# A change to a kernel

A Trainium2 kernel in Tile for eight cores. Each change is traced through the code before it is run; then its result is given, and at the end why.

## The inputs

From the reference program:

~~~python
D_MODEL = 2048
BATCH = 1
SEQ = 256
DEPTH = 2
N_MIXERS = 2
N_MOBA = (DEPTH + 1) // 2
N_RET = DEPTH // 2
MOBA_HEAD_DIM = 128
MOBA_HEADS = D_MODEL // MOBA_HEAD_DIM
MOBA_BLOCK = 256
MOBA_TOPK = 3
MOBA_Q_CHUNK = 32
ROPE_THETA = 10000.0
RET_HEADS = max(4, D_MODEL // 256)
RET_QK_DIM = D_MODEL // RET_HEADS
RET_V_DIM = 2 * D_MODEL // RET_HEADS
RET_CHUNK = 256
GN_EPS = 1e-5
FFN_DIM = 256 * ((8 * D_MODEL // 3 + 255) // 256)
CONV_WIDTH = 3
LN_EPS = 1e-5
DEEPNORM_ALPHA = (2 * DEPTH) ** 0.25
DEEPNORM_BETA = (8 * DEPTH) ** -0.25
PAD_MULT = math.lcm(MOBA_BLOCK, RET_CHUNK, MOBA_Q_CHUNK)
kernel_name = "moba_retnet_convffn_deepnorm_hybrid"
_drawn_inputs = setup_float32
def setup_float32(seed: int = 0) -> dict:
    key = jax.random.key(0)
    ks = jax.random.split(key, 14)
    D, F = D_MODEL, FFN_DIM
    nrm = lambda k, shape, scale: jax.random.normal(k, shape, jnp.float32) * scale
    return {
        "x": nrm(ks[0], (BATCH, SEQ, D), 1.0),
        "moba_wqkv": nrm(ks[1], (N_MOBA, D, 3 * D), D ** -0.5),
        "moba_wo": nrm(ks[2], (N_MOBA, D, D), D ** -0.5 * DEEPNORM_BETA),
        "ret_wq": nrm(ks[3], (N_RET, D, RET_HEADS * RET_QK_DIM), D ** -0.5),
        "ret_wk": nrm(ks[4], (N_RET, D, RET_HEADS * RET_QK_DIM), D ** -0.5),
        "ret_wv": nrm(ks[5], (N_RET, D, RET_HEADS * RET_V_DIM), D ** -0.5),
        "ret_wg": nrm(ks[6], (N_RET, D, RET_HEADS * RET_V_DIM), D ** -0.5),
        "ret_wo": nrm(ks[7], (N_RET, RET_HEADS * RET_V_DIM, D),
                      (RET_HEADS * RET_V_DIM) ** -0.5 * DEEPNORM_BETA),
        "ffn_w_in": nrm(ks[8], (DEPTH, D, 2 * F), D ** -0.5),
        "ffn_conv_w": nrm(ks[9], (DEPTH, CONV_WIDTH, 2 * F), CONV_WIDTH ** -0.5),
        "ffn_conv_b": nrm(ks[10], (DEPTH, 2 * F), 0.01),
        "ffn_w_out": nrm(ks[11], (DEPTH, F, D), F ** -0.5 * DEEPNORM_BETA),
        "ln_g": 1.0 + nrm(ks[12], (DEPTH, 2, D), 0.02),
        "ln_b": nrm(ks[13], (DEPTH, 2, D), 0.02),
    }
def setup_float32(seed=0):
    import zlib
    import numpy as np
    out = dict(_drawn_inputs(seed))
    spreads = {}
    factors = {'ffn_conv_b': 8.0}
    for name, (base, spread) in spreads.items():
        noise = np.random.default_rng([zlib.crc32(name.encode()), seed]).standard_normal(out[name].shape)
        drawn = base * np.exp(spread * noise) if base else spread * noise
        out[name] = __import__('jax').numpy.asarray(drawn.astype(out[name].dtype))
    for name, factor in factors.items():
        out[name] = (out[name] * factor).astype(out[name].dtype)
    return out
def setup_inputs():
    return {k: jnp.asarray(v).astype(jnp.bfloat16) for k, v in setup_float32(0).items()}
~~~

## The kernel

This version passes the check below.

~~~python
import ml_dtypes
import numpy as np
from concourse import mybir
import concourse.bass as bass
BF = mybir.dt.bfloat16
F32 = mybir.dt.float32
ACTF = mybir.ActivationFunctionType
ALU = mybir.AluOpType
AX = mybir.AxisListType
GROUPS = [list(range(8))]
D = 2048
FFN = 5632
FC = FFN // 8
ALPHA = 4.0 ** 0.25
NEG = -1.0e30
def input_shard_spec():
    s = ("core_a", "core_b", "hbm")
    return {
        "moba_wo": (None, s, None),
        "ret_wq": (None, None, s),
        "ret_wk": (None, None, s),
        "ret_wv": (None, None, s),
        "ret_wg": (None, None, s),
        "ret_wo": (None, s, None),
        "ffn_w_out": (None, s, None),
    }
def _tables():
    pos = np.arange(256, dtype=np.float32)
    invm = np.float32(10000.0) ** (-np.arange(0, 128, 2, dtype=np.float32) / np.float32(128))
    am = (pos[:, None] * invm[None, :]).astype(np.float32).T
    cm, sm = np.cos(am), np.sin(am)
    cos_m = np.concatenate([cm, cm], 0)
    sin_m = np.concatenate([sm, -sm], 0)
    invr = np.float32(10000.0) ** (-np.arange(0, 256, 2, dtype=np.float32) / np.float32(256))
    ar = (pos[:, None] * invr[None, :]).astype(np.float32).T
    rope = np.stack([cos_m, sin_m, np.cos(ar), np.sin(ar)], 1).astype(np.float32)
    i = np.arange(128)
    mask = np.where(i[None, :] <= i[:, None], 0.0, NEG).astype(np.float32)
    tok = (((i[:, None] % 32) // 8) == (np.arange(32)[None, :] // 8)).astype(np.float32) / 2048.0
    blk = ((i[:, None] // 8) == (i[None, :] // 8)).astype(np.float32) / 2048.0
    epsv = np.tile(np.array([[1e-5 * 256]], np.float32), (128, 1))
    misc = np.concatenate([mask, tok, blk, epsv], 1).astype(np.float32)
    sel = (np.arange(136)[None, :] == (i[:, None] % 16) * 8 + 7).astype(np.float32)
    ident = np.concatenate([np.eye(128), sel], 1).astype(ml_dtypes.bfloat16)
    lg = np.log1p(-np.exp2(-5.0 - np.arange(8, dtype=np.float32))).astype(np.float32)
    n = np.arange(256, dtype=np.float32)
    m = np.arange(128, dtype=np.float32)
    diff = n[None, :] - m[:, None]
    dec = np.where(diff[None] >= 0, np.exp(np.maximum(diff, 0.0)[None] * lg[:, None, None]), 0.0)
    dec = (dec / 16.0).astype(np.float32).reshape(8 * 128, 256)
    return rope, misc, dec, ident
def kernel(tc, ins, outs):
    nc = tc.nc
    x = ins["x"]
    out = outs[0]
    rope_np, misc_np, dec_np, id_np = _tables()
    rope_d = nc.inline_tensor(rope_np)
    misc_d = nc.inline_tensor(misc_np)
    dec_d = nc.inline_tensor(dec_np)
    id_d = nc.inline_tensor(id_np)
    pid = nc.sync.partition_id()
    ppid = nc.gpsimd.partition_id()
    sync_dep = mybir.DependencyInfo(mybir.DependencyClass.Sync, mybir.DependencyReason.DATA)
    from contextlib import ExitStack
    es = ExitStack()
    with es:
        cst = es.enter_context(tc.sbuf_pool(name="cst", bufs=1))
        wp = es.enter_context(tc.sbuf_pool(name="wp", bufs=1))
        wk = es.enter_context(tc.sbuf_pool(name="wk", bufs=2))
        ex = es.enter_context(tc.sbuf_pool(name="ex", bufs=2))
        ps1 = es.enter_context(tc.psum_pool(name="ps1", bufs=3))
        ps3 = es.enter_context(tc.psum_pool(name="ps3", bufs=3))
        psm = es.enter_context(tc.psum_pool(name="psm", bufs=2))
        chain = []
        lim = [1100 * 1024]
        def load_small(dst, src, after=None):
            i = nc.gpsimd.dma_start(out=dst, in_=src)
            if after is not None:
                tc.add_manual_dep(i.ins, after.ins.name, sync_dep, reason="dma order")
        def load(dst, src):
            i = nc.sync.dma_start(out=dst, in_=src)
            size = 2
            for n in dst.shape:
                size *= n
            tot = size
            for prev, sz in reversed(chain):
                tot += sz
                if tot > lim[0]:
                    tc.add_manual_dep(i.ins, prev.ins.name, sync_dep, reason="dma throttle")
                    break
            chain.append((i, size))
            return i
        xn = [wp.tile([128, D], BF, name=f"xn{h}", tag="wo", bufs=6) for h in range(2)]
        xT = [ex.tile([128, 16, 128], BF, name=f"xT{h}", tag="b4", bufs=5) for h in range(2)]
        misc = cst.tile([128, 289], F32, name="misc")
        idsel = cst.tile([128, 264], BF, name="idsel")
        ident = idsel[:, 0:128]
        rope = cst.tile([128, 4, 256], F32, name="rope")
        dec = cst.tile([128, 256], F32, name="dec")
        nc.scalar.dma_start(out=idsel[:], in_=id_d[:])
        load(xn[0][:, 0:1024], x[0, 0:128, 0:1024])
        nc.scalar.dma_start(out=misc[:], in_=misc_d[:])
        load(xn[0][:, 1024:2048], x[0, 0:128, 1024:2048])
        def w4(name, tag="w4"):
            return wp.tile([128, 2048], BF, name=name, tag=tag, bufs=12 if tag == "w4" else 6)
        def load_cols(dst, src):
            for c0, c1 in ((0, 1024), (1024, 2048)):
                load(dst[:, c0:c1], src[:, c0:c1])
        def load_rows(ap, name, rows, cols, dyn=None, tag="w4"):
            per = 2048 // cols
            tiles = []
            for k0 in range(0, rows // 128, per):
                t = w4(f"{name}{k0}", tag)
                tv = t[:].rearrange("p (k c) -> p k c", k=per)
                csl = slice(0, cols) if dyn is None else bass.ds(dyn, cols)
                if per > 1:
                    hp = per // 2
                    for j in range(2):
                        r0 = (k0 + j * hp) * 128
                        load(tv[:, j * hp:(j + 1) * hp, :], ap[r0:r0 + hp * 128, csl].rearrange("(k p) c -> p k c", p=128))
                else:
                    load_cols(tv[:, 0, :], ap[k0 * 128:(k0 + 1) * 128, :])
                tiles.append(tv)
            def acc(k, c0, c1):
                return tiles[k // per][:, k % per, c0:c1]
            return acc
        wqkv = ins["moba_wqkv"][0]
        aq = load_rows(wqkv, "mq", D, 256, pid * 256)
        nc.scalar.dma_start(out=rope[:, 0:2, 0:128], in_=rope_d[:, 0:2, 0:128])
        load(xn[1][:, 0:1024], x[0, 128:256, 0:1024])
        load(xn[1][:, 1024:2048], x[0, 128:256, 1024:2048])
        ak = load_rows(wqkv, "mk", D, 256, pid * 256 + 2048)
        av = load_rows(wqkv, "mv", D, 256, pid * 256 + 4096)
        awo = load_rows(ins["moba_wo"][0], "mo", 256, 2048)
        gate = chain[-9][0]
        load_small(rope[:, 0:2, 128:256], rope_d[:, 0:2, 128:256], chain[-16][0])
        hown = []
        for h in range(2):
            t = wk.tile([128, 256], BF, name=f"xo{h}", tag=f"lnhb{h}")
            load_small(t[:], x[0, bass.ds(ppid * 16 + h * 128, 16), :].rearrange("t (c f) -> (t c) f", c=8), gate)
            hown.append(t)
        lnt = {}
        def load_ln(i, j, after=None):
            for nm in ("g", "b"):
                t = cst.tile([128, 256], BF, name=f"ln{nm}{i}{j}", tag=f"ln{nm}", bufs=4)
                src = ins["ln_" + nm][i, j, :].rearrange("(c f) -> c f", c=8).unsqueeze(0).broadcast_to([16, 8, 256])
                load_small(t[:], src, after)
                lnt[(nm, i, j)] = t
        load_ln(0, 0, gate)
        def load_conv(l, after=None):
            st = cst.tile([4, 2, FC], BF, name=f"cst{l}", tag="cstage")
            cw = ins["ffn_conv_w"][l].rearrange("q (g f) -> q g f", g=2)
            cb = ins["ffn_conv_b"][l].rearrange("(g f) -> g f", g=2)
            load_small(st[0:3, :, :], cw[:, :, bass.ds(ppid * FC, FC)], after)
            load_small(st[3:4, :, :], cb[:, bass.ds(ppid * FC, FC)].unsqueeze(0), after)
            return st
        cstage = [load_conv(0, gate), None]
        SPL = [(0, 384), (384, 704)]
        def load_ffn(l):
            wi = ins["ffn_w_in"][l]
            tiles = {}
            for ci, (c0, c1) in enumerate(SPL):
                w = c1 - c0
                for kk in range(0, 16, 4):
                    for gi in range(2):
                        t = wp.tile([128, 4, w], BF, name=f"wi{l}_{ci}_{kk}_{gi}", tag=f"wi{ci}", bufs=8)
                        for q in range(0, 4, 2):
                            r0 = (kk + q) * 128
                            load(t[:, q:q + 2, :], wi[r0:r0 + 256, bass.ds(pid * FC + gi * FFN + c0, w)].rearrange("(k p) c -> p k c", p=128))
                        tiles[(ci, kk // 4, gi)] = t
            return tiles
        padw = {}
        def load_wout(l):
            wo = ins["ffn_w_out"][l]
            ts = {}
            for k in range(6):
                n = 128 if k < 5 else 64
                t = wp.tile([128, 2048], BF, name=f"wo{l}_{k}", tag="wo", bufs=6)
                if n == 128:
                    load_cols(t[:], wo[k * 128:k * 128 + n, :])
                else:
                    padw[l] = t
                    load(t[0:n, :], wo[k * 128:k * 128 + n, :])
                ts[k] = t
            return ts
        lim[0] = 800 * 1024
        wi0 = load_ffn(0)
        lim[0] = 1050 * 1024
        wo0 = load_wout(0)
        lim[0] = 900 * 1024
        rq = load_rows(ins["ret_wq"][0], "rq", D, 256)
        rk = load_rows(ins["ret_wk"][0], "rk", D, 256)
        rv = load_rows(ins["ret_wv"][0], "rv", D, 512)
        rg = load_rows(ins["ret_wg"][0], "rg", D, 512)
        rwo = load_rows(ins["ret_wo"][0], "ro", 512, 2048, tag="wo")
        wi1 = load_ffn(1)
        wo1 = load_wout(1)
        mask = misc[:, 0:128]
        tokm = misc[:, 128:160]
        blk = misc[:, 160:288]
        epsv = misc[:, 288:289]
        nhalf = cst.tile([128, 1], F32, name="nhalf")
        nc.gpsimd.memset(nhalf[:], -0.5)
        ub = cst.tile([128, 11, 258], BF, name="ub")
        nc.vector.memset(ub[:, 0:2, :], 0.0)
        nc.gpsimd.memset(ub[:, 2:11, 0:2], 0.0)
        zub = ub[:].rearrange("p a b -> p (a b)")
        def warm(n):
            p = ps3.tile([128, 512], F32, name="p3")
            for _ in range(n):
                nc.tensor.matmul(p[:], zub[:, 0:128], zub[:, 0:512], start=True, stop=True)
        def conv_consts(l):
            p = psm.tile([128, 11, 4], BF, name="cps", tag="m")
            st = cstage[l]
            for gi in range(2):
                for i in range(5):
                    nc.tensor.transpose(p[:, gi * 5 + i, :], st[0:4, gi, i * 128:(i + 1) * 128], ident[0:4, 0:4])
                nc.tensor.transpose(p[gi * 64:gi * 64 + 64, 10, :], st[0:4, gi, 640:704], ident[0:4, 0:4])
            t = cst.tile([128, 11, 4], F32, name=f"cw{l}")
            nc.vector.tensor_copy(t[:], p[:])
            return t
        def make_xT(h):
            for g in range(0, 16, 8):
                p = psm.tile([128, 8, 128], BF, name="xtp", tag="m")
                for k in range(8):
                    nc.tensor.transpose(p[:, k, :], xn[h][:, (g + k) * 128:(g + k + 1) * 128], ident)
                nc.vector.tensor_copy(xT[h][:, g:g + 4, :], p[:, 0:4, :])
                nc.scalar.copy(xT[h][:, g + 4:g + 8, :], p[:, 4:8, :])
        def reduce_scatter(part):
            m = ex.tile([128, 256], BF, name="rsm")
            with tc.collective(replica_groups=GROUPS, shared_outs=[m[:]], shared_ins=[part[:]], sems=1) as cc:
                (r,) = cc.sems
                n = cc.remote_dma_broadcast_einops(
                    m[:], part[:], remote_sem=r, reduce="R (S t) (c f) -> S (t c) f", op=ALU.add,
                    sizes={"S": 8, "t": 16, "c": 8, "f": 256})
                cc.wait_inc(r, n, acquire=[m[:]], acquire_for_writing=[part[:]])
            return m
        def all_gather(src, dst, pat, sizes=None):
            with tc.collective(replica_groups=GROUPS, shared_outs=[dst], sems=1) as cc:
                (r,) = cc.sems
                n = cc.remote_dma_broadcast_einops(dst, src, remote_sem=r, repeat=pat, sizes=sizes)
                cc.wait_inc(r, n, acquire=[dst])
        cuts = [0, 1024, 1536, 2048]
        def new_rv():
            t = ex.tile([128, 2048], BF, name="rv", bufs=1)
            return [t[:, a:b] for a, b in zip(cuts, cuts[1:])]
        def push(cc, part, rv, q, sem):
            return cc.remote_dma_broadcast_einops(
                rv[q], part[:, cuts[q]:cuts[q + 1]], remote_sem=sem,
                rearrange="R (S t) f -> S (R t) f", sizes={"R": 8, "S": 8, "t": 16})
        def rsum(rv):
            ps = psm.tile([128, 256], F32, name="rsum", tag="m")
            for c in range(8):
                q = 0 if c < 4 else (2 if c >= 6 else 1)
                o = c * 256 - cuts[q]
                nc.tensor.matmul(ps[:], idsel[:, 135 - c:263 - c], rv[q][:, o:o + 256], start=(c == 0), stop=(c == 7))
            return ps[:]
        def ln_gather(i, j, h, mode, box, m, fast=False, nxt=None):
            if mode == "out":
                pts = [128] if h == 0 else [32, 32, 64]
                dst = [ex.tile([pt, 2048], BF, name="fin", tag="b4", bufs=5) for pt in pts]
                pat = "R (t c) f -> S (R t) (c f)"
            else:
                pts = [128]
                dst = [ex.tile([128, 8, 256], BF, name=f"hT{h}", tag="b4", bufs=5)]
                pat = "R p f -> S p R f"
            nd = len(dst)
            m2 = [] if nxt is None else new_rv()
            with tc.collective(replica_groups=GROUPS, shared_outs=[d[:] for d in dst] + m2, sems=nd + (nxt is not None)) as cc:
                s = wk.tile([128, 2], F32, name="lns")
                z = wk.tile([128, 2, 32], F32, name="lnz")
                y = wk.tile([128, 256], F32, name="lny")
                nc.vector.scalar_tensor_tensor(y[:], hown[h][:], ALPHA, m, op0=ALU.mult, op1=ALU.add, accum_out=s[:, 0:1])
                yield
                sq = wk.tile([128, 256], BF, name="lnsq")
                nc.scalar.activation(sq[:], y[:], ACTF.Square, accum_out=s[:, 1:2])
                if fast:
                    rp = psm.tile([128, 1], F32, name="lnrp", tag="m")
                    nc.tensor.matmul(rp[:], blk, s[:, 0:1], start=True, stop=True)
                    rq = psm.tile([128, 1], F32, name="lnrq", tag="m")
                    nc.tensor.matmul(rq[:], blk, epsv, start=True, stop=False)
                    rr = wk.tile([128, 2], F32, name="lnrr")
                    nc.vector.tensor_copy(rr[:, 0:1], rp[:])
                    nc.vector.scalar_tensor_tensor(rr[:, 1:2], rr[:, 0:1], -1.0, rr[:, 0:1], op0=ALU.mult, op1=ALU.mult)
                else:
                    nc.vector.tensor_scalar(z[:, 0, :], tokm, s[:, 0:1], None, op0=ALU.mult)
                yield
                rs = wk.tile([128, 1], F32, name="lnr")
                v = wk.tile([128, 1], F32, name="lnv")
                if fast:
                    nc.tensor.matmul(rq[:], blk, s[:, 1:2], start=False, stop=True)
                    yield
                    nc.vector.tensor_scalar(v[:], rq[:], rr[:, 1:2], 1e-5, op0=ALU.add, op1=ALU.max)
                    nc.gpsimd.tensor_tensor(rs[:], v[:], nhalf[:], op=ALU.pow)
                else:
                    nc.vector.tensor_scalar(z[:, 1, :], tokm, s[:, 1:2], 1e-5 / 32, op0=ALU.mult, op1=ALU.add)
                    zt = wk.tile([128, 2, 32], F32, name="lnzt")
                    nc.vector.transpose(zt[:].rearrange("p a b -> p (a b)"), z[:].rearrange("p a b -> p (a b)"))
                    rr = wk.tile([128, 2], F32, name="lnrr")
                    nc.vector.tensor_reduce(rr[:], zt[:], axis=AX.X, op=ALU.add)
                    yield
                    nc.vector.scalar_tensor_tensor(v[:], rr[:, 0:1], rr[:, 0:1], rr[:, 1:2], op0=ALU.mult, op1=ALU.subtract)
                    nc.vector.tensor_scalar(v[:], v[:], -1.0, 1e-5, op0=ALU.mult, op1=ALU.max)
                    nc.gpsimd.tensor_tensor(rs[:], v[:], nhalf[:], op=ALU.pow)
                n1 = wk.tile([128, 256], F32, name="lnn")
                nc.vector.scalar_tensor_tensor(n1[:], y[:], rr[:, 0:1], lnt[("g", i, j)][:], op0=ALU.subtract, op1=ALU.mult)
                yield
                hb = wk.tile([128, 256], BF, name="lnhb", tag=f"lnhb{h}")
                nc.vector.scalar_tensor_tensor(hb[:], n1[:], rs[:], lnt[("b", i, j)][:], op0=ALU.mult, op1=ALU.add)
                hown[h] = hb
                if mode == "out":
                    src = hb
                else:
                    yield
                    p = psm.tile([128, 2, 16, 8], BF, name="lntp", tag="m")
                    for s2 in range(2):
                        nc.tensor.transpose(p[:, s2].rearrange("p t c -> p (t c)"), hb[:, s2 * 128:(s2 + 1) * 128], ident)
                    src = wk.tile([128, 256], BF, name="lnhs")
                    if mode == "k":
                        ov = src[:].rearrange("p (c s t) -> p s t c", c=8, s=2)
                    else:
                        ov = src[:].rearrange("p (t c s) -> p s t c", c=8, s=2)
                    nc.vector.tensor_copy(ov, p[:])
                ns, p0 = [], 0
                for d, r, pt in zip(dst, cc.sems, pts):
                    sz = {"R": 8, "t": pt // 8, "c": 8, "f": 256} if mode == "out" else None
                    ns.append(cc.remote_dma_broadcast_einops(d[:], src[p0:p0 + pt, :], remote_sem=r, repeat=pat, sizes=sz))
                    p0 += pt
                if nxt is not None:
                    yield
                    part = box["part", nxt]
                    n2 = sum(push(cc, part, m2, q, cc.sems[nd]) for q in range(3))
                for d, r, n in zip(dst, cc.sems, ns):
                    cc.wait_inc(r, n, acquire=[d[:]])
                if mode != "out":
                    box["hT", h] = (hT_k if mode == "k" else hT_t)(dst[0])
                if nxt is not None:
                    yield
                    cc.wait_inc(cc.sems[nd], n2, acquire=[t for t in m2])
                    box["rv", nxt] = m2
            if mode == "out":
                ov = out[0, h * 128:(h + 1) * 128, :].rearrange("(R t) f -> R t f", R=8)
                t0 = 0
                for q, (d, pt) in enumerate(zip(dst, pts)):
                    eng = nc.scalar if q % 2 else nc.sync
                    eng.dma_start(out=ov[:, t0:t0 + pt // 8, :], in_=d[:])
                    t0 += pt // 8
                return
            if nxt is None:
                yield
        def exchange(i, j, h, mode, box):
            t = ex.tile([128, 8, 256], BF, name="rv", bufs=1)
            with tc.collective(replica_groups=GROUPS, shared_outs=[t[:]], sems=1) as cc:
                yield
                (r,) = cc.sems
                n = cc.remote_dma_broadcast_einops(
                    t[:], box["part", h][:], remote_sem=r, rearrange="R (S t) (c f) -> S (t c) R f",
                    sizes={"R": 8, "S": 8, "t": 16, "c": 8, "f": 256})
                cc.wait_inc(r, n, acquire=[t[:]])
            nc.gpsimd.tensor_tensor(t[:, 0:4, :], t[:, 0:4, :], t[:, 4:8, :], op=ALU.add)
            yield
            for w in (2, 1):
                nc.vector.tensor_tensor(t[:, 0:w, :], t[:, 0:w, :], t[:, w:2 * w, :], op=ALU.add)
            yield from ln_gather(i, j, h, mode, box, t[:, 0, :])
        def exchange_rs(i, j, h, mode, box):
            m = reduce_scatter(box["part", h])
            yield
            yield from ln_gather(i, j, h, mode, box, m[:])
        def exchange_fast(i, j, h, mode, box, nxt=None):
            rv = new_rv()
            with tc.collective(replica_groups=GROUPS, shared_outs=[t for t in rv], sems=3) as cc:
                yield
                part = box["part", h]
                ns = []
                for q in range(3):
                    ns.append(push(cc, part, rv, q, cc.sems[q]))
                    if q < 2:
                        yield
                for q in range(3):
                    cc.wait_inc(cc.sems[q], ns[q], acquire=[rv[q]])
            yield
            yield from ln_gather(i, j, h, mode, box, rsum(rv), fast=True, nxt=nxt)
        def hT_k(dst):
            v = dst[:].rearrange("p r (k t) -> p r k t", k=16)
            return lambda k: v[:, :, k, :]
        def hT_t(dst):
            v = dst[:].rearrange("p r (t k) -> p (r t) k", k=16)
            return lambda k: v[:, :, k]
        def out_proj(h, lhs, rhs, early, late, box, act=False, cut=()):
            part = ex.tile([128, 2048], BF, name="part", tag="b4", bufs=5)
            box["part", h] = part
            ks = early + late
            ps = [ps3.tile([128, 512], F32, name="p3") for _ in range(3)]
            def mm(c, p, k):
                nc.tensor.matmul(p[:], lhs(k), rhs(k, c * 512, (c + 1) * 512), start=(k == ks[0]), stop=(k == ks[-1]))
            def evac(c, p):
                if act:
                    nc.scalar.copy(part[:, c * 512:(c + 1) * 512], p[:])
                elif c % 2 == 0:
                    nc.scalar.copy(part[:, c * 512:(c + 1) * 512], p[:])
                else:
                    nc.vector.tensor_copy(part[:, c * 512:(c + 1) * 512], p[:])
            for n, k in enumerate(early):
                if n in cut:
                    yield
                for c in range(3):
                    mm(c, ps[c], k)
            yield "early"
            for k in late[:-1]:
                for c in range(3):
                    mm(c, ps[c], k)
            for c in range(3):
                mm(c, ps[c], ks[-1])
                evac(c, ps[c])
                if c:
                    yield
            for q in range(2):
                p = ps1.tile([128, 256], F32, name="p3h", tag="s1")
                c0 = 1536 + q * 256
                for k in ks:
                    nc.tensor.matmul(p[:], lhs(k), rhs(k, c0, c0 + 256), start=(k == ks[0]), stop=(k == ks[-1]))
                if act or q:
                    nc.scalar.copy(part[:, c0:c0 + 256], p[:])
                else:
                    nc.vector.tensor_copy(part[:, c0:c0 + 256], p[:])
            yield
        qkT, vt, att = {}, {}, {}
        def moba_qk(h, part, j0=0, j1=32):
            acc = (aq, ak)[part]
            if j0 == 0:
                att["pq", h, part] = ps1.tile([128, 2, 128], F32, name="pqk", tag="s1")
            pq = att["pq", h, part]
            for j in range(j0, j1):
                k, ti = divmod(j, 2)
                nc.tensor.matmul(pq[:, ti, :], acc(k, ti * 128, ti * 128 + 128), xT[h][:, k, :], start=(j == 0), stop=(j == 31))
        def moba_rope(h, part):
            pq = att["pq", h, part]
            tsl = slice(h * 128, h * 128 + 128)
            cosb = rope[:, 0, tsl].unsqueeze(1).broadcast_to([128, 2, 128])
            sinb = rope[:, 1, tsl].unsqueeze(1).broadcast_to([128, 2, 128])
            sw = wk.tile([128, 2, 128], F32, name="mosw", bufs=2)
            m1 = wk.tile([128, 2, 128], F32, name="mom1", bufs=2)
            nc.vector.tensor_tensor(m1[:], pq[:], cosb, op=ALU.mult)
            for a, b in ((0, 64), (64, 0)):
                nc.vector.tensor_tensor(sw[a:a + 64], pq[b:b + 64], sinb[b:b + 64], op=ALU.mult)
            qk = cst.tile([128, 2, 128], BF, name=f"moqk{h}{part}")
            nc.vector.tensor_tensor(qk[:], m1[:], sw[:], op=ALU.add)
            qkT[h, part] = qk
        def moba_v(h, k0, k1):
            if k0 == 0:
                att["pv", h] = ps1.tile([128, 256], F32, name="pv", tag="s1")
            pv = att["pv", h]
            for k in range(k0, k1):
                nc.tensor.matmul(pv[:], xT[h][:, k, :], av(k, 0, 256), start=(k == 0), stop=(k == 15))
            if k1 == 16:
                t = cst.tile([128, 256], BF, name=f"mov{h}")
                nc.scalar.copy(t[:], pv[:])
                vt[h] = t
        def moba_scores(h):
            nk = h + 1
            p = psm.tile([128, 2, 2, 128], F32, name="scps", tag="m")
            for hd in range(2):
                for kb in range(nk):
                    nc.tensor.matmul(p[:, hd, kb, :], qkT[h, 0][:, hd, :], qkT[kb, 1][:, hd, :], start=True, stop=True)
            sc = wk.tile([128, 2, 2, 128], F32, name="sc", tag="t2k", bufs=2)
            mb = mask.unsqueeze(1).broadcast_to([128, 2, 128])
            if h == 1:
                nc.scalar.copy(sc[:, :, 0, :], p[:, :, 0, :])
            nc.vector.tensor_tensor(sc[:, :, h, :], p[:, :, h, :], mb, op=ALU.add)
            mx = wk.tile([128, 2], F32, name="mx")
            att["sc", h] = (sc, mx)
            nc.vector.tensor_reduce(mx[:], sc[:, :, 0:nk, :], axis=AX.XY, op=ALU.max)
            sca = 128.0 ** -0.5
            nc.vector.tensor_scalar(mx[:], mx[:], -sca, None, op0=ALU.mult)
        def moba_exp(h):
            nk = h + 1
            sca = 128.0 ** -0.5
            sc, mx = att["sc", h]
            pe = wk.tile([128, 2, 2, 128], BF, name="pexp", tag="t1k", bufs=6)
            rsum = wk.tile([128, 2], F32, name="rsum")
            for hd in range(2):
                nc.scalar.activation(pe[:, hd, 0:nk, :], sc[:, hd, 0:nk, :], ACTF.Exp, bias=mx[:, hd:hd + 1], scale=sca,
                                     accum_out=rsum[:, hd:hd + 1])
            att["pe", h] = (pe, rsum)
        def moba_norm(h):
            nk = h + 1
            pe, rsum = att["pe", h]
            nc.vector.reciprocal(rsum[:], rsum[:])
            for hd in range(2):
                nc.vector.tensor_scalar(pe[:, hd, 0:nk, :], pe[:, hd, 0:nk, :], rsum[:, hd:hd + 1], None, op0=ALU.mult)
            att["pe", h] = pe
        def moba_pt(h):
            nk = h + 1
            pt = psm.tile([128, 2, 2, 128], BF, name="ptp", tag="m")
            for hd in range(2):
                for kb in range(nk):
                    nc.tensor.transpose(pt[:, hd, kb, :], att["pe", h][:, hd, kb, :], ident)
            pts = wk.tile([128, 2, 2, 128], BF, name="pts", tag="t1k", bufs=6)
            if h:
                nc.scalar.copy(pts[:, :, 0:nk, :], pt[:, :, 0:nk, :])
            else:
                nc.vector.tensor_copy(pts[:, :, 0:nk, :], pt[:, :, 0:nk, :])
            att["pts", h] = pts
        def moba_po(h):
            nk = h + 1
            po = psm.tile([128, 2, 128], F32, name="po", tag="m")
            for hd in range(2):
                for kb in range(nk):
                    nc.tensor.matmul(po[:, hd, :], vt[kb][:, hd * 128:(hd + 1) * 128], att["pts", h][:, hd, kb, :],
                                     start=(kb == 0), stop=(kb == nk - 1))
            oT = wk.tile([128, 2, 128], BF, name="oT")
            nc.scalar.copy(oT[:], po[:])
            att["oT", h] = oT
        def moba_out(h, box):
            oT = att["oT", h]
            return out_proj(h, lambda k: oT[:, k, :], lambda k, a, b: awo(k, a, b), [0], [1], box, act=(h == 1))
        hids = []
        for h in range(2):
            t = cst.tile([128, 6, 128], BF, name=f"hid{h}")
            nc.gpsimd.memset(t[64:128, 5, :], 0.0)
            hids.append(t)
        mixw = {}
        def ffn(l, h, wi, wo, cw, box):
            hT = box["hT", h]
            t0 = 2 + h * 128
            hid = hids[h]
            first = int(l == 0 and h == 0)
            def lhs(gi, i, k):
                c0 = i * 128
                ci = 0 if c0 < 384 else 1
                c0 -= SPL[ci][0]
                n = min(128, SPL[ci][1] - SPL[ci][0] - c0)
                return wi[(ci, k // 4, gi)][:, k % 4, c0:c0 + n]
            slots = []
            for i in range(5):
                slots.append((i, 0))
                slots.append((5 + i, 1))
            slots.append((10, None))
            pus, c1s, c0s, gts = {}, {}, {}, {}
            if h == 0:
                mixw[l] = wp.tile([128, 16, 128], BF, name=f"mx{l}", tag="mx", bufs=1)
            mx = mixw[l]
            if h == 0:
                nc.gpsimd.memset(padw[l][64:128, :], 0.0)
            def mix(kk):
                for gi in range(2):
                    nc.gpsimd.tensor_copy(mx[:, kk * 4:kk * 4 + 4, gi * 64:gi * 64 + 64], wi[(1, kk, gi)][:, :, 256:320])
            def stage1(n):
                ti, gi = slots[n]
                p = ps1.tile([128, 128], F32, name="pu", tag="s1")
                if ti < 10:
                    for k in range(16):
                        nc.tensor.matmul(p[:], lhs(gi, ti % 5, k), hT(k), start=(k == 0), stop=(k == 15))
                else:
                    for k in range(16):
                        nc.tensor.matmul(p[:], mx[:, k, :], hT(k), start=(k == 0), stop=(k == 15))
                pus[n] = p
            def conv1(n):
                ti, gi = slots[n]
                p = pus[n]
                nc.scalar.copy(ub[:, ti, t0:t0 + 128], p[:])
                c2 = wk.tile([128, 128], F32, name="c2", bufs=3)
                nc.scalar.activation(c2[:], p[:], ACTF.Identity, bias=cw[:, ti, 3:4], scale=cw[:, ti, 2:3])
                c1 = wk.tile([128, 128], F32, name="c1", bufs=3)
                nc.vector.scalar_tensor_tensor(c1[:], ub[:, ti, t0 - 1:t0 + 127], cw[:, ti, 1:2], c2[:], op0=ALU.mult, op1=ALU.add)
                c1s[n] = c1
            def last(o, ti, c1, a, b):
                nc.vector.scalar_tensor_tensor(o, ub[a:b, ti, t0 - 2:t0 + 126], cw[a:b, ti, 0:1], c1[a:b, :], op0=ALU.mult, op1=ALU.add)
            def stage2(n):
                ti, gi = slots[n]
                if ti < 10:
                    c0 = wk.tile([128, 128], BF, name="c0", bufs=5)
                    last(c0[:], ti, c1s[n], 0, 128)
                    c0s[n] = c0
                else:
                    cg = wk.tile([64, 128], BF, name="cg", bufs=1)
                    cv = wk.tile([64, 128], BF, name="cv", bufs=1)
                    last(cg[:], 10, c1s[n], 0, 64)
                    last(cv[:], 10, c1s[n], 64, 128)
                    c0s[n] = (cg, cv)
            def gelu(n):
                ti, gi = slots[n]
                if ti < 5:
                    gt = wk.tile([128, 128], BF, name="gt", bufs=3)
                    nc.scalar.activation(gt[:], c0s[n][:], ACTF.Gelu_apprx_tanh)
                    gts[ti] = gt
                elif ti == 10:
                    gt = wk.tile([64, 128], BF, name="gt2", bufs=1)
                    nc.scalar.activation(gt[:], c0s[n][0][:], ACTF.Gelu_apprx_tanh)
                    gts[ti] = gt
            def gmul(n):
                ti, gi = slots[n]
                if gi == 1:
                    nc.vector.tensor_tensor(hid[:, ti - 5, :], c0s[n][:], gts[ti - 5][:], op=ALU.mult)
                elif gi is None:
                    nc.vector.tensor_tensor(hid[0:64, 5, :], c0s[n][1][:], gts[10][:], op=ALU.mult)
            for n in range(11):
                stage1(n)
                if n >= 1:
                    conv1(n - 1)
                if n >= 2:
                    stage2(n - 2)
                if n >= 3:
                    gelu(n - 3)
                    gmul(n - 3)
                if h == 0 and n in (5, 6):
                    mix(2 * n - 10)
                    mix(2 * n - 9)
                yield
            conv1(10)
            stage2(9)
            gelu(8)
            gmul(8)
            stage2(10)
            gmul(9)
            gelu(10)
            gmul(10)
            def lo(k):
                return hid[:, k, :]
            def ro(k, a, b):
                return wo[k][:, a:b]
            yield from out_proj(h, lo, ro, [0, 1, 2, 3][:4 - first], [3, 4, 5][1 - first:], box, cut=() if first else (2,))
        rst = {}
        def retention(h, box):
            hT = box["hT", h]
            pq = ps1.tile([128, 2, 2, 128], F32, name="prq", tag="s1")
            for ti in range(4):
                acc = (rq, rk)[ti // 2]
                o = (ti % 2) * 128
                for k in range(16):
                    nc.tensor.matmul(pq[:, ti // 2, ti % 2, :], acc(k, o, o + 128), hT(k), start=(k == 0), stop=(k == 15))
                yield
            tsl = slice(h * 128, h * 128 + 128)
            m1 = wk.tile([128, 2, 2, 128], F32, name="rom1", tag="t2k", bufs=2)
            m2 = wk.tile([128, 2, 2, 128], F32, name="rom2", tag="t2k", bufs=2)
            m1f = m1[:].rearrange("p a b t -> p (a b) t")
            m2f = m2[:].rearrange("p a b t -> p (a b) t")
            pqf = pq[:].rearrange("p a b t -> p (a b) t")
            nc.vector.tensor_tensor(m1f, pqf, rope[:, 2, tsl].unsqueeze(1).broadcast_to([128, 4, 128]), op=ALU.mult)
            nc.vector.tensor_tensor(m2f, pqf, rope[:, 3, tsl].unsqueeze(1).broadcast_to([128, 4, 128]), op=ALU.mult)
            qk = cst.tile([128, 2, 2, 128], BF, name=f"rqk{h}")
            nc.vector.tensor_tensor(qk[:, :, 0, :], m1[:, :, 0, :], m2[:, :, 1, :], op=ALU.subtract)
            nc.vector.tensor_tensor(qk[:, :, 1, :], m2[:, :, 0, :], m1[:, :, 1, :], op=ALU.add)
            pv = ps1.tile([128, 512], F32, name="prv", tag="s1")
            for k in range(12):
                nc.tensor.matmul(pv[:], hT(k), rv(k, 0, 512), start=(k == 0), stop=False)
                if k % 4 == 3:
                    yield
            pss = psm.tile([128, 2, 128], F32, name="rss", tag="m")
            rst[h] = [qk, None]
            for mb in range(h + 1):
                for d in range(2):
                    nc.tensor.matmul(pss[:, mb, :], rst[mb][0][:, 1, d, :], qk[:, 0, d, :], start=(d == 0), stop=(d == 1))
            sT = wk.tile([128, 2, 128], BF, name="sT")
            for mb in range(h + 1):
                o = (h - mb) * 128
                nc.vector.tensor_tensor(sT[:, mb, :], pss[:, mb, :], dec[:, o:o + 128], op=ALU.mult)
            for k in range(12, 16):
                nc.tensor.matmul(pv[:], hT(k), rv(k, 0, 512), start=False, stop=(k == 15))
            vt = cst.tile([128, 512], BF, name=f"rvt{h}")
            nc.scalar.copy(vt[:], pv[:])
            rst[h][1] = vt
            yield
            gates = {}
            def gmm(e, k0, k1):
                if k0 == 0:
                    gates["p", e] = ps1.tile([128, 128], F32, name="prg", tag="s1")
                pg = gates["p", e]
                for k in range(k0, k1):
                    nc.tensor.matmul(pg[:], hT(k), rg(k, e * 128, e * 128 + 128), start=(k == 0), stop=(k == 15))
                if k1 == 16:
                    gate = wk.tile([128, 128], BF, name="gate", bufs=4)
                    nc.scalar.activation(gate[:], pg[:], ACTF.Silu)
                    gates[e] = gate
            gmm(0, 0, 16)
            yield
            py = psm.tile([128, 512], F32, name="py", tag="m")
            for mb in range(h + 1):
                nc.tensor.matmul(py[:], sT[:, mb, :], rst[mb][1][:], start=(mb == 0), stop=(mb == h))
            st = wk.tile([128, 6], F32, name="gst")
            nc.vector.bn_stats(st[:], py[:])
            mv = wk.tile([128, 2], F32, name="gmv")
            nc.vector.bn_aggr(mv[:], st[:])
            v = wk.tile([128, 1], F32, name="gv")
            nc.vector.tensor_scalar(v[:], mv[:, 1:2], 1e-5, None, op0=ALU.add)
            rs = wk.tile([128, 1], F32, name="gr")
            nc.gpsimd.tensor_tensor(rs[:], v[:], nhalf[:], op=ALU.pow)
            yield
            yn = wk.tile([128, 512], BF, name="yn", tag="t1k", bufs=6)
            nc.vector.tensor_scalar(yn[:], py[:], mv[:, 0:1], rs[:], op0=ALU.subtract, op1=ALU.mult)
            gyT = wk.tile([128, 4, 128], BF, name="gyT", tag="t1k", bufs=6)
            gys = {}
            def gmul(e):
                gy = wk.tile([128, 128], BF, name="gy", bufs=4)
                nc.vector.tensor_tensor(gy[:], yn[:, e * 128:(e + 1) * 128], gates[e][:], op=ALU.mult)
                gys[e] = gy
            def gtr(e):
                pt = psm.tile([128, 128], BF, name="gyp", tag="m")
                nc.tensor.transpose(pt[:], gys[e][:], ident)
                nc.scalar.copy(gyT[:, e, :], pt[:])
            gmm(1, 0, 16)
            yield
            gmm(2, 0, 16)
            gmul(0)
            gmul(1)
            yield
            gmm(3, 0, 13)
            gtr(0)
            gtr(1)
            gmul(2)
            gmm(3, 13, 16)
            gmul(3)
            op = out_proj(h, lambda k: gyT[:, k, :], lambda k, a, b: rwo(k, a, b), [0, 1, 2], [3], box, cut=(1, 2))
            next(op)
            yield
            gtr(2)
            next(op)
            yield
            gtr(3)
            next(op)
            yield
            yield from op
        box = {}
        def steps(g, n):
            for _ in range(n):
                next(g, None)
        def chain_(*gs):
            for g in gs:
                for v in g:
                    yield v
        def weave(main, side, at, extra=None, xat=()):
            at, xat = list(at), list(xat)
            slot = 0
            for _ in main:
                while at and at[0] <= slot:
                    next(side, None)
                    at.pop(0)
                while xat and xat[0] <= slot:
                    next(extra, None)
                    xat.pop(0)
                slot += 1
            for _ in at:
                next(side, None)
        def late_loads():
            load_ln(0, 1)
            yield
            load_small(rope[:, 2:4, :], rope_d[:, 2:4, :])
            load_small(dec[:], dec_d[bass.ds(ppid * 128, 128), :])
            yield
            cstage[1] = load_conv(1)
            yield
            load_ln(1, 0)
            yield
            load_ln(1, 1)
            yield
        E = mybir.EngineType
        with tc.manual_schedule(engines={E.PE, E.Activation, E.DVE, E.Pool}):
            warm(8)
            make_xT(0)
            moba_qk(0, 0)
            moba_rope(0, 0)
            make_xT(1)
            moba_qk(0, 1)
            moba_rope(0, 1)
            moba_qk(1, 0, 0, 20)
            moba_scores(0)
            moba_exp(0)
            moba_norm(0)
            moba_qk(1, 0, 20, 32)
            moba_v(0, 0, 16)
            moba_pt(0)
            moba_rope(1, 0)
            xA = exchange_fast(0, 0, 0, "k", box, nxt=1)
            next(xA)
            moba_qk(1, 1, 0, 10)
            moba_po(0)
            moba_qk(1, 1, 10, 32)
            moba_rope(1, 1)
            op = moba_out(0, box)
            steps(op, 2)
            next(xA)
            next(op)
            next(xA)
            next(op)
            next(xA)
            moba_scores(1)
            moba_v(1, 0, 16)
            moba_exp(1)
            warm(1)
            next(xA)
            warm(2)
            moba_norm(1)
            next(xA)
            next(xA)
            moba_pt(1)
            warm(1)
            next(xA)
            moba_po(1)
            next(xA)
            next(xA)
            op = moba_out(1, box)
            steps(op, 9)
            cw0 = conv_consts(0)
            next(xA)
            def chained():
                yield from xA
                yield from ln_gather(0, 0, 1, "k", box, rsum(box["rv", 1]))
            eB = chained()
            fA = ffn(0, 0, wi0, wo0, cw0, box)
            def until(g):
                for v in g:
                    if v == "early":
                        return
                    yield
            weave(until(fA), eB, [3, 4, 4, 5, 6, 8])
            eA = exchange(0, 1, 0, "t", box)
            next(eA)
            fB = ffn(0, 1, wi0, wo0, cw0, box)
            steps(fB, 3)
            steps(fA, 9)
            next(eA)
            ll = late_loads()
            eB = exchange(0, 1, 1, "t", box)
            weave(fB, chain_(eA, eB), [3, 4, 5, 5, 6, 8, 10], ll, [0, 2, 6, 8])
            next(eB)
            cw1 = conv_consts(1)
            weave(retention(0, box), eB, [6, 6, 7, 7, 9, 11], ll, [9])
            eA = exchange_rs(1, 0, 0, "k", box)
            next(eA)
            weave(retention(1, box), eA, [4, 5, 6, 7, 8, 10])
            eB = exchange_rs(1, 0, 1, "k", box)
            next(eB)
            weave(ffn(1, 0, wi1, wo1, cw1, box), eB, [4, 5, 6, 6, 7, 10])
            eA = exchange_rs(1, 1, 0, "out", box)
            next(eA)
            xB = exchange_fast(1, 1, 1, "out", box)
            weave(ffn(1, 1, wi1, wo1, cw1, box), chain_(eA, xB), [4, 5, 6, 7, 9, 13, 14])
            for _ in xB:
                pass
~~~

## The check

Each version is built for the chip and then run in the instruction-level simulator with its race detector on. The run must end, and the outputs must be finite and agree with the reference within bounds. A version can fail by a data race, a semaphore race, a deadlock, NaN or inf, wrong values, a read of memory that it has not written, or a refusal by the build. The simulator fills memory that was never written with NaN and refuses most reads of bytes that still belong to an earlier tile. Tile gives a tile its slot at its first write; tiles of one tag take their slots in the order in which the code first writes them, while other ready work may be reordered; a deadlock over slots is found when the kernel is built.

## Change 1, to the kernel above

~~~diff
--- before.py
+++ after.py
@@ -357,9 +357,8 @@
                     t[:], box["part", h][:], remote_sem=r, rearrange="R (S t) (c f) -> S (t c) R f",
                     sizes={"R": 8, "S": 8, "t": 16, "c": 8, "f": 256})
                 cc.wait_inc(r, n, acquire=[t[:]])
-            nc.gpsimd.tensor_tensor(t[:, 0:4, :], t[:, 0:4, :], t[:, 4:8, :], op=ALU.add)
-            yield
-            for w in (2, 1):
+            yield
+            for w in (4, 2, 1):
                 nc.vector.tensor_tensor(t[:, 0:w, :], t[:, 0:w, :], t[:, w:2 * w, :], op=ALU.add)
             yield from ln_gather(i, j, h, mode, box, t[:, 0, :])
         def exchange_rs(i, j, h, mode, box):
@@ -562,7 +561,8 @@
                 c2 = wk.tile([128, 128], F32, name="c2", bufs=3)
                 nc.scalar.activation(c2[:], p[:], ACTF.Identity, bias=cw[:, ti, 3:4], scale=cw[:, ti, 2:3])
                 c1 = wk.tile([128, 128], F32, name="c1", bufs=3)
-                nc.vector.scalar_tensor_tensor(c1[:], ub[:, ti, t0 - 1:t0 + 127], cw[:, ti, 1:2], c2[:], op0=ALU.mult, op1=ALU.add)
+                eng = nc.gpsimd if gi == 1 else nc.vector
+                eng.scalar_tensor_tensor(c1[:], ub[:, ti, t0 - 1:t0 + 127], cw[:, ti, 1:2], c2[:], op0=ALU.mult, op1=ALU.add)
                 c1s[n] = c1
             def last(o, ti, c1, a, b):
                 nc.vector.scalar_tensor_tensor(o, ub[a:b, ti, t0 - 2:t0 + 126], cw[a:b, ti, 0:1], c1[a:b, :], op0=ALU.mult, op1=ALU.add)
@@ -603,9 +603,8 @@
                 if n >= 3:
                     gelu(n - 3)
                     gmul(n - 3)
-                if h == 0 and n in (5, 6):
-                    mix(2 * n - 10)
-                    mix(2 * n - 9)
+                if h == 0 and 6 <= n < 10:
+                    mix(n - 6)
                 yield
             conv1(10)
             stage2(9)
@@ -824,7 +823,7 @@
             weave(fB, chain_(eA, eB), [3, 4, 5, 5, 6, 8, 10], ll, [0, 2, 6, 8])
             next(eB)
             cw1 = conv_consts(1)
-            weave(retention(0, box), eB, [6, 6, 7, 7, 9, 11], ll, [9])
+            weave(retention(0, box), eB, [5, 6, 6, 7, 9, 11], ll, [9])
             eA = exchange_rs(1, 0, 0, "k", box)
             next(eA)
             weave(retention(1, box), eA, [4, 5, 6, 7, 8, 10])
~~~

### Trace

1. The diff, hunk by hunk.
   - `exchange`: the Pool add of `t[:, 4:8, :]` into `t[:, 0:4, :]` is removed. The DVE loop becomes `for w in (4, 2, 1)`, and the `yield` stands before it. Buffer: `t`, [128, 8, 256] bf16, tag `rv`, bufs=1.
   - `conv1`: the product of `ub` with `cw[:, ti, 1:2]`, plus `c2`, runs on Pool where `gi == 1`, else on DVE. Tag `c1` (bufs=3), tag `c2` (bufs=3), `ub`, `cw`.
   - `ffn` loop: `mix` runs once each at n = 6, 7, 8, 9, where it ran twice each at n = 5 and 6. Buffer `mx`, reads of `wi[(1, kk, gi)]`.
   - Driver: `weave(retention(0, box), eB, ...)` slots go from [6, 6, 7, 7, 9, 11] to [5, 6, 6, 7, 9, 11].

2. Arithmetic of `exchange`. With w=4, DVE adds t[0:4] and t[4:8], writing t[0:4]; with w=2, t[0:2] += t[2:4]; with w=1, t[0] += t[1]. All eight contributions reach t[:, 0, :], in the same pairing as before and with the same bf16 rounding between levels. The output of w=4 coincides exactly with its first input, covering elements 0 to 1023 of each partition, while the second input is 1024 to 2047. `tensor_tensor` has no 2-port mode, so no half of the operand is overwritten ahead of its own read. The values are unchanged.

3. Does the moved add lose the wait for the remote data? `cc.wait_inc(r, n, acquire=[t[:]])` stays inside the collective and is still traced before the `yield`; the first DVE add is traced after it and reads the acquired tile. The removed Pool instruction carried a Pool-to-DVE hand-over that only concerned its own output. The three DVE adds form a read-after-write chain on one engine. The Trainium skill says of VectorE that the DRAIN after every DVE op does not make such a read safe; these adds are ordinary traced tile accesses, and Tile generates the semaphores, as for the former w=2 then w=1 pair.

4. Could `t` be overwritten by the next exchange before the moved add? Counting yields: `exchange` has two, and non-fast `ln_gather` in mode "t" has six (after y, z, rr, n1, hb, and the final one). `eA` receives two `next` calls before the FFN weave. The seven weave steps take its six remaining yields, and the seventh ends it and enters `eB` to its first yield. So `eB`'s `rv` tile is opened only after all of `eA`'s adds and its `y` are traced. The tag has one slot, and its release depends on those DVE reads. No overlap remains. The yield total of the generator is also unchanged, so no later step shifts.

5. The retention weave. The single `next(eB)` after the FFN weave takes `eB` to its second yield, behind `wait_inc`; `box["part", 1]` exists, since `fB` has been exhausted. Six steps follow: the adds and y at slot 5, z at 6, rr at 6, n1 at 7, hb at 9, and the transpose, gather and `box["hT", 1]` at 11. Any steps left at the end of the main generator run in `for _ in at`. Thus `box["hT", 1]` is set before `retention(1, box)` reads it. The steps that moved, y and rr, allocate no PSUM tile in the non-fast path; `lntp` keeps its place at 11. The order of tag `m` is unchanged.

6. `mix` timing. Is every part of `mx` written before its reader? `stage1(10)` has `ti` = 10 and reads `mx[:, k, :]` for k = 0..15. The condition `6 <= n < 10` gives mix(0) at n=6, mix(1) at 7, mix(2) at 8 and mix(3) at 9. Each fills k = 4kk..4kk+3, columns 0:64 for gi=0 and 64:128 for gi=1. All 16 by 128 columns are traced before n=10 begins. The h=1 pass reuses `mixw[l]`. Source columns 256:320 lie inside the 320-wide ci=1 tiles. This closes on the bounds `6 <= n < 10`.

7. Layer 1's `mx` shares the one slot of tag `mx`. Its first write is at n=6 of `ffn(1, 0)`, while the last reader of layer 0 is `stage1(10)` of `fB`, long before it in program order. The later release of wi0's ci=1 tiles cannot block wi1 in a cycle: `fB` still reads those tiles itself, and none of its work needs wi1.

8. `conv1` on Pool: operand legality. The output `c1` is F32 in SBUF; `ub` is bf16 SBUF; `cw` is an F32 [128, 1] SBUF column; `c2` is F32 SBUF, written by ACT. The PSUM tile `p` is read only by `nc.scalar.copy` and the ACT activation. The rule that GpSimd cannot touch PSUM is therefore kept. Partitions are all 0 to 127, starting at 0 for every operand.

9. Does Pool have `scalar_tensor_tensor`? The Trainium skill does not say for this instruction; it states that ordinary elementwise work runs there, each core on its own 16 partitions, and the code runs `nc.gpsimd.tensor_tensor` with add and pow. No printed line refuses it, though this remains the main exposure to a build refusal.

10. Which slots change engine? Slots run (0,0), (5,1), (1,0), (6,1), ..., (4,0), (9,1), (10,None). So n = 1, 3, 5, 7, 9 go to Pool; the even ones and 10 stay on DVE. For n=1, `ub[:, 5, t0-1:t0+127]`: at h=0, t0=2 reads columns 1..128, with column 1 zeroed by memset and 2..128 written by the ACT copy above. At h=1, t0=130 reads 129..256, with 129 left by the first half. The bytes are defined, and ACT-to-Pool ordering is Tile's semaphore.

11. Slots of `c1`: does alternation of engines break the three-deep ring? Iteration n writes c1(n-1) and then reads c1(n-2). c1(n-1) needs the slot of c1(n-4), whose reader `stage2(n-4)` was traced at iteration n-2. For n=4, c1(3) on Pool waits for DVE's stage2(0), traced at n=2. For n=10, c1(9) waits for stage2(6), traced at n=8. At the tail, c1(10) takes c1(7)'s slot, read at n=9. Every wait points backward in program order. `c2` is likewise read by an instruction traced immediately after its write.

12. Can Pool's in-order queue close a cycle? At n=10, Pool holds mix(3) of iteration 9 and then the conv1(9) product; mix(3) needs only loaded weights, while conv1(9) needs ACT's c2 and copy, which need PE's stage1(9). PE's stage1(10) needs mix(3), which precedes conv1(9) on Pool. The pow in `ln_gather` and the `late_loads` DMAs also wait on earlier traced work only. With the engines in manual order, program order is a valid completion order.

13. Cross-core staleness on Pool: `mix` and the product both read and write the same partitions, and neither reads what another Pool instruction wrote on other partitions. The result also goes to DVE through a semaphore.

14. Weighing: the data paths, slots and waits all close. The riskiest new access is the Pool product into `c1`, read by DVE in `last`; it closes on `conv1(n - 1)` being traced an iteration before `stage2` of the same slot, with SBUF operands only. The residual doubt is whether the build accepts that instruction on Pool. The forecast is a pass.

Verdict before the run: it passes the check (chance of passing: 77 in 100).

### Result

The version was refused by the build.

~~~text
ValueError: I-852: Engine Pool is invalid for TensorScalarPtr instruction. Must be DVE. A scalar_tensor_tensor runs only on the Vector engine (DVE), and the compiler refuses the program. Use nc.vector.scalar_tensor_tensor
~~~

## Trying a fix

The message refuses a TensorScalarPtr instruction on engine Pool and says that a scalar_tensor_tensor runs only on DVE. The change sets it off with `eng = nc.gpsimd if gi == 1 else nc.vector` followed by `eng.scalar_tensor_tensor(c1[:], ...)`. `slots` gives gi 1 to n = 1, 3, 5, 7 and 9, so `conv1(1)` is the first call to send the instruction to Pool. Step 9 left this open but forecast acceptance. A repair that keeps the work on Pool has to form `ub * cw[:, ti, 1:2] + c2` for those slots with instructions that Pool accepts. The kernel already runs `nc.gpsimd.tensor_tensor`, so a multiply by the broadcast column, then an add of `c2`, keeps the work on Pool. Every other printed scalar_tensor_tensor is on `nc.vector`, so no second place needs mending.

~~~diff
--- before.py
+++ after.py
@@ -562,6 +562,9 @@
                 nc.scalar.activation(c2[:], p[:], ACTF.Identity, bias=cw[:, ti, 3:4], scale=cw[:, ti, 2:3])
                 c1 = wk.tile([128, 128], F32, name="c1", bufs=3)
-                eng = nc.gpsimd if gi == 1 else nc.vector
-                eng.scalar_tensor_tensor(c1[:], ub[:, ti, t0 - 1:t0 + 127], cw[:, ti, 1:2], c2[:], op0=ALU.mult, op1=ALU.add)
+                if gi == 1:
+                    nc.gpsimd.tensor_tensor(c1[:], ub[:, ti, t0 - 1:t0 + 127], cw[:, ti, 1:2].broadcast_to([128, 128]), op=ALU.mult)
+                    nc.gpsimd.tensor_tensor(c1[:], c1[:], c2[:], op=ALU.add)
+                else:
+                    nc.vector.scalar_tensor_tensor(c1[:], ub[:, ti, t0 - 1:t0 + 127], cw[:, ti, 1:2], c2[:], op0=ALU.mult, op1=ALU.add)
                 c1s[n] = c1
             def last(o, ti, c1, a, b):
~~~

From `conv1`, Pool now receives only `tensor_tensor`, on SBUF operands starting at partition 0. The product and the sum stay F32 in `c1`, so no extra tile or space is needed, and each core rereads only its own partitions. `c1` and `c2` keep their rings of three and every wait points backward. New risks are the step-0 innermost broadcast and the mixed bf16 and F32 inputs on Pool. Neither appears in this kernel's Pool calls, but both look ordinary, so a pass is likely. Chance of passing: 87 in 100.

The patched version passed the check.

The pass confirms that the build takes both `nc.gpsimd.tensor_tensor` calls, broadcast and mixed dtypes included, and that values and waits hold in the simulator; the patched version was not run on a chip. It cures the fault and keeps the whole change, giving up only the single instruction per `gi == 1` slot. "Step 9 left this open but forecast acceptance" is false: step 9 names the exposure, and the forecast stands in step 14.

## Why change 1 failed

The deciding rule comes from the message: an instruction is legal per engine, and the engine field alone is refused, whatever the shapes, dtypes and timing. `conv1` names its engine explicitly, so nothing moves the instruction elsewhere. Before the change the same call stood on `nc.vector`. Five of the eleven `conv1` calls of each `ffn` pass were affected, twenty over the four passes, and one suffices for the refusal.

On a chip. The build refuses this version, so no program exists and nothing reaches a chip.

The trace in hindsight. Step 9 left the deciding question open, and step 14 went wrong. Step 9 asked the right question, whether Pool has `scalar_tensor_tensor`, and then leaned on `nc.gpsimd.tensor_tensor` with add and pow, a different instruction, and on "No printed line refuses it". Neither shows that Pool accepts the instruction, and step 9 itself called this the main exposure. Step 14 ranked the access into `c1` as the riskiest point, kept the engine as a residual doubt and forecast a pass, with a chance of 77; that forecast is false.

The printed code held a hint: every `scalar_tensor_tensor` in the passing kernel is on `nc.vector`, while the only compute instructions that the code gives Pool are `memset`, `tensor_tensor` and `tensor_copy`. That pattern suggests the limit but does not prove it. The patched version stays within those instructions.

To carry over. When a change moves an instruction to another engine, check that this exact instruction is legal there; a sibling such as `tensor_tensor` running on Pool says nothing for `scalar_tensor_tensor`, which the build takes only on DVE.
